# A change to a kernel

A Trainium2 kernel in raw Bass. Each change is traced through the code before it is run; then its result is given, and at the end why.

## The inputs

From the reference program:

~~~python
D_MODEL = 1024
BATCH = 1
SEQ = 512
DEPTH = 1
N_MEM = 256
HEAD_DIM = 64
A_HEADS = 8
A_WIDTH = A_HEADS * HEAD_DIM
IDX_HEADS = 4
IDX_DIM = 64
TOPK_MAX = 256
B_HEADS = 4
B_VDIM = 2 * HEAD_DIM
B_WIDTH = B_HEADS * B_VDIM
MIX_WIDTH = A_WIDTH + B_WIDTH
IN_SIZES = (A_WIDTH, HEAD_DIM, HEAD_DIM, IDX_HEADS * IDX_DIM, IDX_DIM, IDX_HEADS,
            2 * B_HEADS * HEAD_DIM, 2 * B_HEADS * HEAD_DIM, B_WIDTH)
IN_COLS = sum(IN_SIZES)
X_HEADS = 4
X_HEAD_DIM = D_MODEL // X_HEADS
D_FF = 2816
CONV_W = 3
ROPE_THETA = 10000.0
EPS = 1e-6
Q_BLOCK = 128
HG_HEADS = 8
HG_DIM = 128
HG_WIDTH = HG_HEADS * HG_DIM
HG_CHUNK = 32
MLA_HEADS = 8
QK_NOPE = 128
QK_ROPE = 64
QK_DIM = QK_NOPE + QK_ROPE
V_DIM = 128
Q_LORA = 3 * D_MODEL // 8
KV_LORA = D_MODEL // 4
MLA_WIDTH = MLA_HEADS * V_DIM
N_BRANCH = 2
IN_SPLITS = (HG_WIDTH, HG_WIDTH, HG_WIDTH, HG_WIDTH,
             Q_LORA, KV_LORA, QK_ROPE, MLA_WIDTH,
             N_BRANCH * D_MODEL)
IN_COLS_2 = sum(IN_SPLITS)
def setup_inputs(seed=0):
    out = dict(first_inputs(seed))
    for name, value in second_inputs(seed + 1).items():
        if name != "x":
            out[name + "_2"] = value
    return out
def setup_inputs(seed=0):
    import zlib
    import numpy as np
    out = dict(_drawn_inputs(seed))
    spreads = {}
    factors = {'g_qa': 8.0,
     'g_ka': 8.0,
     'g_qb': 4.534,
     'g_kb': 4.815,
     'lam_q1': 6.18,
     'lam_k1': 8.0,
     'g_xattn': 8.0,
     'g_mem': 8.0,
     'g_xq': 8.0,
     'g_xk': 8.0,
     'g_ffn': 3.823,
     'conv_b': 5.629,
     'norm_g_2': 7.658,
     'b_gate_2': 8.0,
     'lb_logits_2': 8.0,
     'hg_norm_g_2': 29.887,
     'q_a_g_2': 8.0,
     'kv_a_g_2': 8.0,
     'final_norm_g_2': 7.716,
     'lam_k2': 2.925}
    for name, (base, spread) in spreads.items():
        noise = np.random.default_rng([zlib.crc32(name.encode()), seed]).standard_normal(out[name].shape)
        drawn = base * np.exp(spread * noise) if base else spread * noise
        out[name] = __import__('jax').numpy.asarray(drawn.astype(out[name].dtype))
    for name, factor in factors.items():
        out[name] = (out[name] * factor).astype(out[name].dtype)
    return out
~~~

## The kernel

This version passes the check below. Parts that the changes do not touch are left out, as marked.

~~~python
import math
from contextlib import ExitStack
import concourse.bass as bass
from concourse import mybir
F32 = mybir.dt.float32
F32R = mybir.dt.float32r
I32 = mybir.dt.int32
ALU = mybir.AluOpType
ACT = mybir.ActivationFunctionType
AX = mybir.AxisListType
P = 128
D = 1024
DC = D // P
SEQ = 512
TB = SEQ // P
N_MEM = 256
MB = N_MEM // P
BANKS = 8
BANK = 512
EPS = 1e-6
# ... lines 21 to 24 left out
X_HEADS, X_HEAD = 4, 256
D_FF = 2816
FC = D_FF // P
CONV_W = 3
LAMBDA_INIT = 0.8 - 0.6 * math.exp(-0.3 * 0)
HG_HEADS, HG_CHUNK = 8, 32
MLA_HEADS, NOPE, PE_DIM, V_DIM = 8, 128, 64, 128
Q_LORA, KV_LORA = 384, 256
# ... lines 33 to 38 left out
class Weights:
    RAW, SPLIT, SIZE = 2, 3, 2048
    def __init__(self, nc, ctx):
        sb = lambda name, n, dt: ctx.enter_context(nc.sbuf_tensor(name, [P, n, self.SIZE], dt))
# ... lines 43 to 45 left out
        sem = lambda name: ctx.enter_context(nc.semaphore(name))
# ... lines 47 to 50 left out
        self.tiles = []
# ... lines 52 to 57 left out
        before = self.need[-self.RAW] if len(self.tiles) >= self.RAW else 0
        self.tiles.append((chunks, cols, pieces))
        self.need.append(before + 16 * len(pieces))
    def plan_rows(self, w, k_chunks, col_tiles, per=4):
# ... lines 62 to 68 left out
    def view(self, ring, i, slots):
        kn, n, _ = self.tiles[i]
        return ring[:, i % slots, 0:kn * n].rearrange("p (k n) -> p k n", k=kn)
    def load_upto(self, sp, last):
        while self.n_loaded <= min(last, self.last()):
# ... lines 74 to 77 left out
            for k, c0, n, src in self.tiles[i][2]:
                dst = raw[:, :, :] if k is None else raw[:, k, c0:c0 + n]
                if k is not None and len(src.shape) == 3:
                    dst = dst.rearrange("p (h c) -> p h c", h=src.shape[1])
                sp.dma_start(dst, src).then_inc(self.loaded[i % self.RAW], 16)
            self.n_loaded += 1
    def round_upto(self, act, last):
        while self.n_rounded <= min(last, self.last()):
            i = self.n_rounded
            act.wait_ge(self.loaded[i % self.RAW], self.need[i])
            if i >= self.SPLIT:
                act.wait_ge(*self.used_at[i - self.SPLIT])
            act.activation(self.view(self.hi, i, self.SPLIT), self.view(self.raw, i, self.RAW),
                           ACT.Copy).then_inc(self.rounded, 1)
            self.n_rounded += 1
    def split_upto(self, pool, last):
        while self.n_split <= min(last, self.last()):
            i = self.n_split
            pool.wait_ge(self.rounded, i + 1)
            pool.tensor_tensor(self.view(self.lo, i, self.SPLIT), self.view(self.raw, i, self.RAW),
                               self.view(self.hi, i, self.SPLIT).bitcast(F32),
                               ALU.subtract).then_inc(self.split, 1)
            self.n_split += 1
# ... lines 101 to 106 left out
    def release(self, ins, sem=None, value=None):
        if sem is None:
            self.n_used += 1
            ins.then_inc(self.used, 1)
            sem, value = self.used, self.n_used
        self.used_at.append((sem, value))
class Core:
    def __init__(self, nc, ctx):
        self.nc = nc
        self.w = Weights(nc, ctx)
        self.bank = [ctx.enter_context(nc.psum_tensor(f"bank{i}", [P, BANK], F32))
                     for i in range(BANKS)]
        sem = lambda name: ctx.enter_context(nc.semaphore(name))
        self.ready = sem("product_ready")
        self.freed = sem("product_read")
# ... lines 122 to 126 left out
    def sem(self, name):
        self.n_sems += 1
        s = self.nc.alloc_semaphore(name=f"{name}_{self.n_sems}")
        self.sems.append(s)
        return s
# ... lines 132 to 135 left out
    def bank_of(self, g):
        return self.bank[self.first_bank + g % (BANKS - self.first_bank)]
# ... lines 138 to 141 left out
    def products_by_rows(self, pe, g, *args, **kw):
        for g in self.product_steps(pe, g, *args, **kw):
            pass
        return g
    def product_steps(self, pe, g, k_chunks, col_tiles, rows=TB, per=4, x0=0, columns=None):
# ... lines 147 to 176 left out
    def copy_steps(self, act, g, k_chunks, jobs, rows=TB, per=4):
# ... lines 178 to 180 left out
        for target, tiles in jobs:
            at = 0
# ... lines 183 to 197 left out
    def copy_group(self, act, g, dst, n):
        self.wait_group(act, g)
        act.activation(dst, self.bank_of(g)[:, 0:n], ACT.Copy).then_inc(self.freed, 1)
    def products_by_columns(self, pe, g, k_chunks, cols, x0=0, columns=None):
        hi, lo = self.w.take(pe, k_chunks, cols)
        for c in range(cols // P):
            self.wait_bank(pe, g)
            for k in range(k_chunks):
                if columns is not None and c == 0:
                    pe.wait_ge(columns.remainder, k + 1)
# ... lines 208 to 216 left out
    def stage(self, ctx, first_bank=0):
        self.first_bank = first_bank
        self.groups_at_start = self.groups
        self.tile0 = self.w.n_taken
        return ctx.enter_context(self.nc.Block())
    def ahead(self, n_tiles):
        return self.tile0 + n_tiles - 1 + self.w.SPLIT - 1
    def stream(self, block, n_tiles, moves=()):
        last = self.ahead(n_tiles)
        moved = self.sem("moved") if moves else None
        @block.sync
        def _(sp):
            for dst, src in moves:
                sp.dma_start(dst, src).then_inc(moved, 16)
            self.w.load_upto(sp, last + self.w.RAW)
            if moves:
                sp.wait_ge(moved, 16 * len(moves))
        @block.gpsimd
        def _(pool):
            self.w.split_upto(pool, last)
    def wait_group(self, eng, g):
        eng.wait_ge(self.ready, self.groups_at_start + g + 1)
def paced(steps, rounds):
    for _ in steps:
        for _round in range(rounds):
            yield
def together(*generators):
    running = list(generators)
    while running:
        running = [g for g in running if next(g, running) is not running]
        yield
class Turn:
    def __init__(self, eng, sem):
        self.eng, self.sem, self.n = eng, sem, 0
# ... lines 251 to 257 left out
def transfer(core, block, moves):
    if not moves:
        return
    moved = core.sem("moved")
    @block.sync
    def _(sp):
        for dst, src in moves:
            sp.dma_start(dst, src).then_inc(moved, 16)
# ... lines 266 to 277 stand in the diff
        if norm is not None:
# ... lines 279 to 300 stand in the diff
        act.wait_ge(self.mean, 1)
        act.activation(self.rms, self.ss, ACT.Sqrt).then_inc(self.rooted, 1)
    def scalar(self, act):
        if self.norm is not None:
            self.scalar_norm(act)
        self.scalar_round(act)
    def scalar_round(self, act):
        for c in range(self.chunks):
            act.wait_ge(self.turned, c + 1)
            act.activation(self.core.xh[:, self.x0 + c, 0:self.rows * P],
                           self.bank(c)[:, 0:self.rows * P], ACT.Copy,
                           scale=1.0 if self.gain is None else self.gain[:, c:c + 1])\
               .then_inc(self.rounded, 1)
    def vector_norm(self, dve):
        dve.wait_ge(self.squared, self.rows)
        dve.tensor_scalar(self.ss, self.ss, 1.0 / self.width, EPS, ALU.mult, ALU.add)\
           .then_inc(self.mean, 1)
        dve.wait_ge(self.rooted, 1)
        dve.reciprocal(self.rstd, self.rms).then_inc(self.mean, 1)
        dve.wait_ge(self.mean, 2)
        for tb in range(self.rows):
            dve.tensor_scalar(self.y[:, tb, 0:self.width], self.src[:, tb, :],
                              self.rstd[:, tb:tb + 1], None, ALU.mult).then_inc(self.scaled, 1)
    def vector(self, dve):
        if self.norm is not None:
            self.vector_norm(dve)
        self.vector_split(dve)
    def vector_split(self, dve):
        for c in range(self.chunks):
            dve.wait_ge(self.rounded, c + 1)
            hi = self.core.xh[:, self.x0 + c, 0:self.rows * P].bitcast(F32)
            lo = self.core.xl[:, self.x0 + c, 0:self.rows * P]
            bank = self.bank(c)[:, 0:self.rows * P]
            if self.gain is None:
                dve.tensor_tensor(lo, bank, hi, ALU.subtract).then_inc(self.remainder, 1)
            else:
                dve.scalar_tensor_tensor(lo, bank, self.gain[:, c:c + 1], hi,
                                         ALU.mult, ALU.subtract).then_inc(self.remainder, 1)
def to_columns(core, *args, **kw):
    with ExitStack() as ctx:
        block = core.stage(ctx)
        columns = Columns(core, *args, **kw)
        @block.tensor
        def _(pe):
            columns.tensor(pe)
        @block.scalar
        def _(act):
            columns.scalar(act)
        @block.vector
        def _(dve):
            columns.vector(dve)
class RowNorm:
    def __init__(self, core, x, y, small, gain=None):
        self.core, self.x, self.y, self.gain = core, x, y, gain
        self.added, self.at_start = core.freed, core.groups_at_start
        self.ss, self.mean, self.rms, self.rstd = (
            small[:, 0:8], small[:, 8:12], small[:, 12:16], small[:, 16:20])
        self.warm = small[:, 20:21]
        self.squared, self.halfway, self.meaned, self.rooted, self.inverse, self.scaled = (
            core.sem(n) for n in ("squared", "halfway", "mean", "rooted", "inverse", "scaled"))
    def scalar(self, act, half):
        for tb in range(TB):
# ... lines 363 to 365 left out
            act.activation(self.y[:, tb, cols], self.x[:, tb, cols], ACT.Square,
                           accum_out=self.ss[:, g:g + 1]).then_inc(self.squared, 1)
# ... lines 368 to 385 left out
    def vector_scale(self, dve, tb):
        dve.wait_ge(self.rooted, tb + 1)
        rstd = self.rstd[:, tb:tb + 1]
# ... lines 389 to 396 left out
def add_groups(core, dve, target, norm=None):
    for g in range(2 * TB):
        half, tb = divmod(g, TB)
# ... lines 400 to 410 left out
def turn_heads(core, moves, gains=None, transfers=()):
    with ExitStack() as ctx:
        turned, by_act, by_dve = (core.sem(n) for n in ("turned", "copied_act", "copied_dve"))
        block = core.stage(ctx)
        transfer(core, block, transfers)
        @block.tensor
        def _(pe):
            for g, (src, blocks, _) in enumerate(moves):
                if g >= BANKS:
                    pe.wait_ge((by_act, by_dve)[g % 2], (g - BANKS) // 2 + 1)
                for tb in range(blocks):
                    ins = pe.transpose(core.bank[g % BANKS][:, tb * P:(tb + 1) * P], src(tb),
                                       core.ident[:, :])
                ins.then_inc(turned, 1)
        @block.scalar
        def _(act):
            for g in range(0, len(moves), 2):
                act.wait_ge(turned, g + 1)
                act.activation(moves[g][2], core.bank[g % BANKS][:, 0:moves[g][1] * P], ACT.Copy,
                               scale=1.0 if gains is None or gains[g] is None else gains[g]).then_inc(by_act, 1)
        @block.vector
        def _(dve):
            for g in range(1, len(moves), 2):
                dve.wait_ge(turned, g + 1)
                dve.tensor_scalar(moves[g][2], core.bank[g % BANKS][:, 0:moves[g][1] * P],
                                  1.0 if gains is None or gains[g] is None else gains[g], None, ALU.mult)\
                   .then_inc(by_dve, 1)
def attention(core, units, scale, buf, beside=None, transfers=()):
    probs, turned_sb, small = buf
# ... lines 440 to 446 left out
    with ExitStack() as ctx:
# ... lines 448 to 451 left out
        block = core.stage(ctx, first_bank=0 if beside is None else 6)
        more = beside or {}
        if "tiles" not in more:
            transfer(core, block, transfers)
        @block.tensor
        def _(pe):
            other = more["tensor"](pe) if "tensor" in more else iter(())
            for i in range(n + 3):
# ... lines 460 to 479 left out
                if 0 <= j < n:
                    _, keys, _, values, width, _ = units[j]
# ... lines 482 to 492 left out
        if "tiles" in more:
            core.stream(block, more["tiles"], moves=transfers)
        @block.vector
        def _(dve):
            turn = Turn(dve, finish_step)
            other = more["vector"](dve) if "vector" in more else iter(())
            for i in range(n + 3):
                if i < n:
# ... lines 501 to 504 left out
                    dve.tensor_tensor_reduce(
                        out=probs[:, i % P_SLOTS, 0:keys], in0=S[i % S_RING][:, 0:keys], in1=bias,
                        scale=scale(i) if callable(scale) else scale, scalar=-3.0e38,
# ... lines 508 to 523 left out
        def _(act):
            other = more["scalar"](act) if "scalar" in more else iter(())
            for i in range(n + 3):
                j = i - 2
                if 0 <= j < n:
# ... lines 529 to 532 left out
                    act.activation(turned_sb[:, j % T_SLOTS, 0:keys], T[j % T_RING][:, 0:keys],
                                   ACT.Copy).then_inc(turned_copied, 1)
                if i < n:
# ... lines 536 to 538 left out
                    act.activation(p, p, ACT.Exp, bias=peak[:, i:i + 1],
                                   accum_out=sums[:, i:i + 1]).then_inc(weights_ready, 1)
# ... lines 541 to 543 left out
def add_product(core, source, target, norm=None, final=None):
    with ExitStack() as ctx:
        block = core.stage(ctx)
        columns = Columns(core, *source[0], **source[1])
        rows_norm = RowNorm(core, target, *norm, gain=final and final[0]) if norm else None
        @block.tensor
        def _(pe):
            columns.tensor(pe)
            core.products_by_rows(pe, 0, DC, HALVES, columns=columns)
        if final is None:
            core.stream(block, 4)
        else:
            gain, gain_source, out, out_stored = final
            gain_in = core.sem("gain_in")
            @block.sync
            def _(sp):
                sp.dma_start(gain, gain_source).then_inc(gain_in, 16)
                core.w.load_upto(sp, core.ahead(4) + core.w.RAW)
                for tb in range(TB):
                    sp.wait_ge(rows_norm.scaled, tb + 1)
                    sp.dma_start(out[:, tb, :], rows_norm.y[:, tb, :]).then_inc(out_stored, 16)
                sp.wait_ge(out_stored, 16 * TB)
            @block.gpsimd
            def _(pool):
                core.w.split_upto(pool, core.ahead(4))
        @block.scalar
        def _(act):
            columns.scalar(act)
            core.w.round_upto(act, core.tile0 + 3)
            if rows_norm is not None:
                rows_norm.scalar(act, 0)
            core.w.round_upto(act, core.ahead(4))
            if rows_norm is not None:
                rows_norm.scalar(act, 1)
        @block.vector
        def _(dve):
            columns.vector(dve)
# ... lines 581 to 586 stand in the diff
    x1, x2 = v[:, :, :, 0:HALF], v[:, :, :, HALF:HEAD]
    wide = lambda a: a.unsqueeze(2).to_broadcast([P, rows, heads, HALF])
    t1 = t1[:, 0:rows * heads * HALF].rearrange("p (t h d) -> p t h d", t=rows, h=heads)
    t2 = t2[:, 0:rows * heads * HALF].rearrange("p (t h d) -> p t h d", t=rows, h=heads)
    turn.wait()
    turn(dve.tensor_tensor(t1, x2, wide(sb), ALU.mult))
    turn(dve.tensor_tensor(t2, x1, wide(sa), ALU.mult))
    turn(dve.tensor_tensor(x1, x1, wide(ca), ALU.mult))
# ... lines 595 to 598 left out
    done(dve.tensor_tensor(x2, x2, t2, ALU.add))
    done.wait()
def plan_weights(w, t):
    w.plan_rows(t["w_in"], DC, IN_TILES)
    for name in ("w_xk", "w_xv", "w_out", "w_xq", "w_xo"):
        w.plan_rows(t[name], DC, HALVES)
    for c in range(FC // 2):
        for c0 in (c * 2 * P, D_FF + c * 2 * P):
            w.plan_rows(t["w_ffn_in"], DC, ((c0, 2 * P),), per=DC)
    for k0 in range(0, FC, 4):
        w.plan_rows(t["w_ffn_out"][k0 * P:min(FC, k0 + 4) * P, :], min(4, FC - k0), HALVES)
    w.plan_rows(t["w_in_2"], DC, [(c, 2 * P) for c in range(HQ, HI, 2 * P)], per=DC)
    w.plan_rows(t["w_in_2"], DC, ((HI, 512), (HI + 512, 512)))
    w.plan_rows(t["w_in_2"], DC, ((HZ, 512), (HZ + 512, 512)))
# ... lines 613 to 626 left out
def two_blocks(nc, t, out, x_saved, y_saved, columns_saved, stop=None):
    ctx = ExitStack()
    with ctx:
        sb = lambda name, shape, dt=F32: ctx.enter_context(nc.sbuf_tensor(name, shape, dt))
        core = Core(nc, ctx)
# ... lines 632 to 635 left out
        columns = sb("column_vectors", [P, 160])
        trig = sb("trig", [P, 2, 2 * TB * HALF])
        small = sb("small", [P, 160])
# ... lines 639 to 642 left out
        out_stored = ctx.enter_context(nc.semaphore("out_stored"))
        def view(at, *dims):
            n = 1
            for d in dims:
                n *= d
            a = arena[:, at:at + n]
            if len(dims) == 2:
                return a.rearrange("p (a b) -> p a b", a=dims[0])
            return a
        g_mix, g_xattn, g_mem, g_ffn, g_second = (columns[:, 8 * i:8 * i + 8] for i in range(5))
        conv_w, conv_b = columns[:, 40:106], columns[:, 106:128]
        q_a_gain, kv_a_gain, lb_logits = columns[:, 128:131], columns[:, 131:133], columns[:, 133:149]
# ... lines 655 to 670 left out
        with ExitStack() as c:
# ... lines 672 to 677 left out
            def _(sp):
                core.w.load_upto(sp, 1)
                sp.wait_ge(made, 1)
                at = 0
# ... lines 682 to 689 left out
                at = 0
# ... lines 691 to 737 left out
            def _(pe):
                pe.wait_ge(made, 5)
                pe.wait_ge(loaded, 16 * N_LOADS)
                pe.transpose(core.bank[0][:, 0:P], rows_v[:, 0, :], ident[:, :])
                pe.transpose(core.bank[0][:, P:2 * P], rows_v[:, 1, :], ident[:, :]).then_inc(turned, 1)
# ... lines 743 to 823 left out
        with ExitStack() as c:
            squared, meaned, rooted, step = (core.sem(s) for s in ("squared", "mean", "rooted", "step"))
            rotated, twice, turned, copied, mem_in = (core.sem(s) for s in (
# ... lines 827 to 851 left out
            def _(sp):
                core.w.load_upto(sp, core.tile0 + 9)
                sp.wait_ge(meaned, 7)
                sp.dma_start(mem, t["mem"].rearrange("l (t p) d -> p (l t) d", p=P)).then_inc(mem_in, 16)
                core.w.load_upto(sp, core.ahead(10) + core.w.RAW)
                sp.wait_ge(mem_in, 16)
            @block.gpsimd
            def _(pool):
                core.w.split_upto(pool, core.ahead(10))
            @block.scalar
            def _(act):
                columns.scalar(act)
                for j, target in enumerate(targets):
# ... lines 865 to 876 left out
                    for i in {1: (0,), 2: (1,), 3: (2, 3)}.get(j, ()):
                        n, at = TB * normed_heads[i][1], i % 2 * 32
# ... lines 879 to 887 left out
            def _(dve):
# ... lines 889 to 891 left out
                def finish(j):
                    src, heads = normed_heads[j]
                    n, at = TB * heads, j % 2 * 32
# ... lines 895 to 910 left out
                for j in range(4):
                    src, heads = normed_heads[j]
                    mean = small[:, j % 2 * 32:j % 2 * 32 + TB * heads]
# ... lines 914 to 925 left out
        with ExitStack() as c:
            scored, rectified, step, summed = (core.sem(s) for s in ("scored", "rectified", "step", "summed"))
            block = core.stage(c)
            columns = Columns(core, mem, g_mem, rows=MB, norm=(mem_scratch, small), first_bank=4,
                              bank_wait=lambda pe, c_: pe.wait_ge(rectified, 4 + c_ + 1))
# ... lines 931 to 997 left out
        def memory_product(target, vector, scalar=None):
# ... lines 999 to 1018 left out
        for b in range(TB):
            keys = (b + 1) * P
            for h in range(B_HEADS):
                first = view(11264, 2, P)[:, h % 2, :]
                target = mix[:, b, 512 + h * P:512 + (h + 1) * P]
# ... lines 1024 to 1046 left out
        def norm_steps(dve):
# ... lines 1048 to 1054 left out
            dve.tensor_scalar(mean_b, mean_b, 1.0 / P, EPS, ALU.mult, ALU.add).then_inc(mean_step, 1)
# ... lines 1056 to 1058 left out
            dve.reciprocal(rstd_b, rms_b).then_inc(normed_b, 1)
# ... lines 1060 to 1072 left out
        def key_square_steps(act):
            for i in range(MB * X_HEADS):
# ... lines 1075 to 1077 left out
                act.activation(squares_k[:, i % 4, :], kN[:, tb, h * X_HEAD:(h + 1) * X_HEAD],
                               ACT.Square, accum_out=mean_k[:, i:i + 1]).then_inc(squared_k, 1)
# ... lines 1080 to 1083 left out
            act.activation(rms_k, mean_k, ACT.Sqrt).then_inc(rooted_k, 1)
            yield
        def key_norm_steps(dve):
# ... lines 1087 to 1093 left out
            dve.reciprocal(rstd_k, rms_k).then_inc(normed_k, 1)
# ... lines 1095 to 1109 left out
                units.append(([(qaT[half, h // 2, b * P:(b + 1) * P], kaT[half, 0:keys])], keys, bias,
                              lambda k: mixed[:, k, HEAD:2 * HEAD], HEAD,
                              weighted(mix[:, b, h * HEAD:(h + 1) * HEAD])))
        attention(core, units, HEAD ** -0.5, buffers, transfers=[(x, x_rows)],
                  beside=memory_product(vN, lambda dve: together(norm_steps(dve), key_norm_steps(dve)),
                                        lambda act: together(square_steps(act), key_square_steps(act))))
        normed = view(0, TB, D)
        add_product(core, ((mix,), {}), x, norm=(normed, small))
# ... lines 1118 to 1134 stand in the diff
        with ExitStack() as c:
            squared, meaned, rooted, scaled = (core.sem(s) for s in ("squared", "mean", "rooted", "scaled"))
            block = core.stage(c)
            columns = Columns(core, normed, g_xattn)
            @block.tensor
            def _(pe):
                columns.tensor(pe)
                core.products_by_rows(pe, 0, DC, HALVES, columns=columns)
            core.stream(block, 4)
            @block.scalar
            def _(act):
                columns.scalar(act)
                for g in range(2 * TB):
                    half, tb = divmod(g, TB)
                    if tb == 0:
                        core.w.round_upto(act, core.tile0 + 2 * half + 3)
                    core.wait_group(act, g)
                    for i in range(2):
                        at = tb * X_HEADS + 2 * half + i
                        act.activation(squares[:, g, i * X_HEAD:(i + 1) * X_HEAD],
                                       core.bank_of(g)[:, i * X_HEAD:(i + 1) * X_HEAD], ACT.Square,
                                       accum_out=q_mean[:, at:at + 1]).then_inc(squared, 1)
                act.wait_ge(meaned, 1)
                act.activation(q_rms, q_mean, ACT.Sqrt).then_inc(rooted, 1)
                core.w.round_upto(act, core.ahead(4))
            @block.vector
            def _(dve):
                columns.vector(dve)
                for g in range(2 * TB):
                    half, tb = divmod(g, TB)
                    dve.wait_ge(squared, 2 * g + 2)
                    dve.tensor_copy(qN[:, tb, half * 512:(half + 1) * 512], core.bank_of(g)[:, :])\
                       .then_inc(core.freed, 1)
                dve.tensor_scalar(q_mean, q_mean, 1.0 / X_HEAD, EPS, ALU.mult, ALU.add)\
                   .then_inc(meaned, 1)
                dve.wait_ge(rooted, 1)
                dve.reciprocal(q_scale, q_rms).then_inc(scaled, 1)
                dve.wait_ge(scaled, 1)
                dve.tensor_scalar(q_scale, q_scale, X_HEAD ** -0.5, None, ALU.mult).then_inc(scaled, 1)
        turn_heads(core, [(lambda tb, q=q: kN[:, tb, q * P:(q + 1) * P], MB, kT[:, q, :])
                          for q in range(DC)] +
                         [(lambda tb, q=q: qN[:, tb, q * P:(q + 1) * P], TB, qT[:, q, :])
                          for q in range(DC)],
                   gains=[xqk_gain[:, q % 2:q % 2 + 1] for q in range(DC)] + [None] * DC)
# ... lines 1179 to 1194 left out
        with ExitStack() as c:
# ... lines 1196 to 1201 left out
            def _(pe):
                columns.tensor(pe)
                for i in range(2 * PAIRS):
                    core.products_by_columns(pe, 2 * i, DC, 2 * P, columns=None if i else columns)
            core.stream(block, 2 * PAIRS)
            @block.scalar
            def _(act):
                columns.scalar(act)
                for i in range(PAIRS):
                    core.w.round_upto(act, core.tile0 + 2 * i + 2)
                    for k in range(2):
# ... lines 1213 to 1216 left out
                        act.activation(conv[:, k, :], core.bank[(4 * i + k) % BANKS][:, :], ACT.Identity,
                                       scale=conv_w[:, 2 * FC + ch:2 * FC + ch + 1],
# ... lines 1219 to 1249 left out
        with ExitStack() as c:
            rounded, remainder = core.sem("rounded"), core.sem("remainder")
# ... lines 1252 to 1295 left out
            def _(dve):
                for i, (k0, kn) in enumerate(K_GROUPS):
                    for k in range(kn):
                        dve.wait_ge(rounded, k0 + k + 1)
                        part = (slice(None), i % 2 * 4 + k)
                        dve.tensor_tensor(core.xl[part], hidden[:, k0 + k, :],
                                          core.xh[part].bitcast(F32), ALU.subtract)\
                           .then_inc(remainder, 1)
                add_groups(core, dve, x, rows_norm)
        if stop == "ffn":
            return finish_debug(core, x, out, out_stored)
        saved_rows = lambda a: a.rearrange("(t p) d -> p t d", p=P)
        Q, K, KI, KON, V = (view(4096 * i, n, 4096 // n) for i, n in enumerate((8, 8, 8, TB, TB)))
        scratch = view(20480, 6, SEQ)
        state = arena[:, 23552:23552 + HG_HEADS * P].rearrange("p (h v) -> p h v", h=HG_HEADS)
        with ExitStack() as c:
# ... lines 1312 to 1316 left out
            def _(pe):
                columns.tensor(pe)
                for i in range(8):
                    core.products_by_columns(pe, 2 * i, DC, 2 * P, columns=None if i else columns)
            core.stream(block, 8, moves=[(saved_rows(x_saved), x)])
            @block.scalar
            def _(act):
                columns.scalar(act)
                for g in range(16):
# ... lines 1326 to 1330 left out
                    dst = sigmoids[:, g % 2, :] if g < 8 else K[:, g - 8, :]
# ... lines 1332 to 1334 left out
            def _(dve):
                columns.vector(dve)
                for g in range(8):
                    dve.wait_ge(sigmoid, g + 1)
                    dve.tensor_tensor(Q[:, g, :], core.bank[g % BANKS][:, :], sigmoids[:, g % 2, :],
                                      ALU.mult).then_inc(core.freed, 1)
                for h in range(8):
                    dve.wait_ge(sigmoid, 8 + h + 1)
                    dve.tensor_scalar(K[:, h, :], K[:, h, :], lower[:, 8 + h:9 + h], lower[:, h:h + 1],
                                      ALU.mult, ALU.add).then_inc(core.freed, 1)
# ... lines 1345 to 1353 left out
            def _(pe):
                core.products_by_rows(pe, 0, DC, HALVES)
            @block.sync
            def _(sp):
                core.w.load_upto(sp, core.ahead(4) + core.w.RAW)
            @block.gpsimd
            def _(pool):
                pool.memset(keep, 1.0).then_inc(kept, 1)
                pool.wait_ge(kept, 1)
                k2 = keep.rearrange("p (n c) -> p n c", c=HG_CHUNK)
                pool.affine_select(out=k2, in_=k2, compare_op=ALU.not_equal, fill=0.0, base=0,
                                   pattern=[[0, SEQ // HG_CHUNK], [1, HG_CHUNK]], channel_multiplier=0)\
                    .then_inc(kept, 1)
                core.w.split_upto(pool, core.ahead(4))
# ... lines 1368 to 1422 left out
        turn_heads(core, [(lambda tb, h=h: K[:, h, tb * P:(tb + 1) * P], TB,
                           KON[:, :, h * P:(h + 1) * P]) for h in range(HG_HEADS)])
# ... lines 1425 to 1427 left out
        with ExitStack() as c:
# ... lines 1429 to 1433 left out
            def _(pe):
                for tb in range(TB):
# ... lines 1436 to 1452 left out
                    for n in range(C):
                        step = tb * C + n
                        rows = slice(n * HG_CHUNK, (n + 1) * HG_CHUNK)
# ... lines 1456 to 1472 left out
            def _(dve):
# ... lines 1474 to 1478 left out
                def mask(tb):
                    if tb >= 2:
                        dve.wait_ge(intra_done, HG_HEADS * (tb - 1))
                    for g in range(2):
                        dve.wait_ge(scores_in, 2 * tb + g + 1)
                        dst = intra[:, tb % 2, g * BANK:(g + 1) * BANK].rearrange("p (h s) -> p h s", h=4)
# ... lines 1485 to 1500 left out
            def _(act):
                for tb in range(TB):
                    for g in range(2):
                        act.wait_ge(out_ready, 2 * tb + g + 1)
                        act.activation(o[:, tb, g * BANK:(g + 1) * BANK], core.bank[2 + tb % 2 * 2 + g][:, :],
                                       ACT.Copy).then_inc(out_read, 1)
        def gated_product(target, gate_buf, norm=None, moves=()):
            with ExitStack() as c:
                gated, squared, meaned, rooted, normed = (core.sem(s) for s in (
# ... lines 1510 to 1512 left out
                mean, rms, rstd = small[:, 0:n], small[:, 32:32 + n], small[:, 64:64 + n]
                @block.tensor
                def _(pe):
                    core.products_by_rows(pe, 0, DC, HALVES)
                core.stream(block, 4, moves)
                @block.scalar
                def _(act):
                    if norm is not None:
                        for tb in range(TB):
                            act.activation(norm[1][:, tb, :], norm[0][:, tb, :], ACT.Square)\
                               .then_inc(squared, 1)
                        core.w.round_upto(act, core.tile0 + 2)
                        act.wait_ge(meaned, TB + 1)
                        act.activation(rms, mean, ACT.Sqrt).then_inc(rooted, 1)
                    for g in range(2 * TB):
# ... lines 1528 to 1530 left out
                        if g >= 2:
                            act.wait_ge(core.freed, core.groups_at_start + g - 1)
# ... lines 1533 to 1536 left out
                def _(dve):
                    if norm is not None:
                        for tb in range(TB):
                            dve.wait_ge(squared, tb + 1)
                            dve.tensor_reduce(mean[:, tb * HG_HEADS:(tb + 1) * HG_HEADS],
                                              norm[1][:, tb, :].rearrange("p (h d) -> p h d", d=P),
                                              AX.X, ALU.add).then_inc(meaned, 1)
                        dve.wait_ge(meaned, TB)
                        dve.tensor_scalar(mean, mean, 1.0 / P, EPS, ALU.mult, ALU.add)\
                           .then_inc(meaned, 1)
                        dve.wait_ge(rooted, 1)
                        dve.reciprocal(rstd, rms).then_inc(normed, 1)
                        dve.wait_ge(normed, 1)
                        for tb in range(TB):
                            xt = norm[0][:, tb, :].rearrange("p (h d) -> p h d", d=P)
                            r = rstd[:, tb * HG_HEADS:(tb + 1) * HG_HEADS].unsqueeze(2)\
# ... lines 1553 to 1555 left out
                    for g in range(2 * TB):
                        dve.wait_ge(gated, g + 1)
                        tt = target(g % TB, g // TB)
                        gate = gate_buf[:, g % 2, :].rearrange("p (h d) -> p h d", d=P)
                        dve.tensor_tensor(tt, tt, gate, ALU.mult).then_inc(core.freed, 1)
        def rows_of(a):
            return lambda tb, half: a[:, tb, half * 512:(half + 1) * 512]\
                .rearrange("p (h d) -> p h d", d=P)
        borrowed = [(part[:, 0:LORA_CHUNKS, :].bitcast(F32), columns_saved[i])
                    for i, part in enumerate((core.xh, core.xl))]
        gated_product(rows_of(o), view(8192, 2, 512), norm=(o, view(0, TB, D)),
                      moves=[(saved, part) for part, saved in borrowed])
# ... lines 1568 to 1613 stand in the diff
        y_b = qnT
        x = view(14848, TB, D)
        units = []
        for b in range(TB):
            keys = (b + 1) * P
            q_tok = slice(b * P, (b + 1) * P)
            for h in range(MLA_HEADS):
                half = slice((h % 2) * HEAD, (h % 2 + 1) * HEAD)
# ... lines 1622 to 1626 left out
        attention(core, units, (NOPE + PE_DIM) ** -0.5, (view(18944, 3, BANK), view(20480, 2, BANK), small),
                  transfers=[(x, saved_rows(x_saved))] + borrowed)
        gates = arena[:, 4096:12288].rearrange("p (n t d) -> p n t d", n=2, t=TB)
        gate_bias = view(12288, 2 * D)
        y_a = view(18944, TB, D)
        gated_product(lambda tb, half: y_b[:, 4 * half:4 * half + 4, tb * P:(tb + 1) * P],
                      view(4096, 2, 512))
        with ExitStack() as c:
            biased, gated = core.sem("biased"), core.sem("gated")
            block = core.stage(c)
            @block.tensor
            def _(pe):
                core.products_by_rows(pe, 0, DC, [(0, 512)] * 4)
            bias_in = core.sem("bias_in")
# ... lines 1641 to 1648 stand in the diff
                core.w.split_upto(pool, core.ahead(8))
            @block.vector
            def _(dve):
                dve.wait_ge(bias_in, 16)
                for g in range(4 * TB):
                    c_, tb = divmod(g, TB)
                    core.wait_group(dve, g)
                    dve.tensor_tensor(gates[:, c_ // 2, tb, c_ % 2 * 512:(c_ % 2 + 1) * 512],
                                      core.bank[g % BANKS][:, :], gate_bias[:, c_ * 512:(c_ + 1) * 512],
                                      ALU.add).then_inc(core.freed, 1)
            @block.scalar
            def _(act):
                for g in range(4 * TB):
                    c_, tb = divmod(g, TB)
                    if tb == 0:
                        core.w.round_upto(act, core.tile0 + 2 * c_ + 3)
                    act.wait_ge(core.freed, core.groups_at_start + g + 1)
                    part = gates[:, c_ // 2, tb, c_ % 2 * 512:(c_ % 2 + 1) * 512]
                    act.activation(part, part, ACT.Sigmoid).then_inc(gated, 1)
                core.w.round_upto(act, core.ahead(8))
        def gate_product(branch, source, **kw):
            with ExitStack() as c:
                step = core.sem("step")
                block = core.stage(c)
                columns = Columns(core, source, **kw)
                @block.tensor
                def _(pe):
                    columns.tensor(pe)
                    core.products_by_rows(pe, 0, DC, HALVES, columns=columns)
                core.stream(block, 4)
                @block.scalar
                def _(act):
                    columns.scalar(act)
                    core.w.round_upto(act, core.ahead(4))
                @block.vector
                def _(dve):
                    columns.vector(dve)
                    for g in range(2 * TB):
                        core.wait_group(dve, g)
                        part = (slice(None), branch, g % TB, slice(g // TB * 512, (g // TB + 1) * 512))
                        dve.tensor_tensor(gates[part], core.bank[g][:, :], gates[part], ALU.mult)\
                           .then_inc(core.freed, 1)
                        if branch:
                            first = (part[0], 0) + part[2:]
                            dve.wait_ge(core.freed, core.groups_at_start + g + 1)
                            dve.tensor_tensor(gates[first], gates[first], gates[part], ALU.add)\
                               .then_inc(step, 1)
        gate_product(0, y_a, gain=hg_gain.to_broadcast([P, HG_HEADS]))
        gate_product(1, y_b, by_head=True)
        add_product(core, ((gates[:, 0],), {}), x, norm=(view(0, TB, D), small),
                    final=(view(12288, D), t["final_norm_g_2"].partition_broadcast(P),
                           out.rearrange("l (t p) d -> p (l t) d", p=P), out_stored))
        assert core.w.n_taken == len(core.w.tiles)
def finish_debug(core, x, out, out_stored):
    with ExitStack() as c:
        block = core.stage(c)
        @block.sync
        def _(sp):
            sp.dma_start(out.rearrange("l (t p) d -> p (l t) d", p=P), x).then_inc(out_stored, 16)
            sp.wait_ge(out_stored, 16)
INPUTS = ("x mem positions g_mix w_in g_qa g_ka g_qb g_kb lam_q1 lam_k1 lam_q2 lam_k2 w_out g_xattn "
# ... lines 1710 to 1716 stand in the diff
    from concourse.bass_utils import run_bass_kernel_spmd as _run
    nc = _bacc.Bacc("TRN2", target_bir_lowering=False, num_devices=1)
    arrays, aps = {}, {}
    for name in INPUTS:
        a = _np.ascontiguousarray(inputs[name])
        arrays[f"in_{name}"] = a
        ap = nc.dram_tensor(f"in_{name}", a.shape, mybir.dt.from_np(a.dtype), kind="ExternalInput").ap()
        is_matrix = name.startswith("w_")
# ... lines 1725 to 1727 left out
    y_saved = nc.dram_tensor("y_saved", (SEQ, D), F32, kind="Internal").ap()
    columns_saved = [nc.dram_tensor(name, (P, LORA_CHUNKS, SEQ), F32, kind="Internal").ap()
                     for name in ("rounded_saved", "remainder_saved")]
    two_blocks(nc, aps, out, x_saved, y_saved, columns_saved, stop=STOP)
    r = _run(nc, [arrays], core_ids=[0])
    return r.results[0]["out"]
~~~

## The check

Each version is built for the chip and then run in the instruction-level simulator with its race detector on. The run must end, and the outputs must be finite and agree with the reference within bounds. A version can fail by a data race, a semaphore race, a deadlock, NaN or inf, wrong values, a read of memory that it has not written, or a refusal by the build. The simulator fills memory that was never written with NaN and refuses most reads of bytes that still belong to an earlier tile.

## Change 1, to the kernel above

~~~diff
--- before.py
+++ after.py
@@ -266,12 +266,12 @@
         sp.wait_ge(moved, 16 * len(moves))
 class Columns:
     def __init__(self, core, src, gain=None, rows=TB, norm=None, width=D, x0=0, by_head=False,
-                 first_bank=0, bank_wait=None, norm_waits=()):
+                 first_bank=0, bank_wait=None, rows_ready=None):
         self.core, self.src, self.gain, self.rows, self.width = core, src, gain, rows, width
         self.x0, self.by_head, self.norm, self.chunks = x0, by_head, norm, width // P
         self.bank = lambda c: core.bank[(first_bank + c) % BANKS]
         self.bank_wait = bank_wait
-        self.norm_waits = norm_waits
+        self.rows_ready = rows_ready
         self.turned, self.rounded, self.remainder = (core.sem(n) for n in (
             "turned", "rounded", "remainder"))
         self.y = src
@@ -279,22 +279,21 @@
             self.squared, self.mean, self.rooted, self.scaled = (core.sem(n) for n in (
                 "squared", "mean", "rooted", "scaled"))
             self.y, small = norm
+            self.rows_ready = (self.scaled, 0)
             self.ss, self.rms, self.rstd = (small[:, 4 * i:4 * i + rows] for i in range(3))
     def tensor(self, pe):
         for c in range(self.chunks):
             if self.bank_wait is not None:
                 self.bank_wait(pe, c)
             for tb in range(self.rows):
-                if self.norm is not None and c == 0:
-                    pe.wait_ge(self.scaled, tb + 1)
+                if self.rows_ready is not None and c == 0:
+                    pe.wait_ge(self.rows_ready[0], self.rows_ready[1] + tb + 1)
                 rows_in = self.y[:, c, tb * P:(tb + 1) * P] if self.by_head \
                     else self.y[:, tb, c * P:(c + 1) * P]
                 ins = pe.transpose(self.bank(c)[:, tb * P:(tb + 1) * P], rows_in,
                                    self.core.ident[:, :])
             ins.then_inc(self.turned, 1)
     def scalar_norm(self, act):
-        for sem, value in self.norm_waits:
-            act.wait_ge(sem, value)
         for tb in range(self.rows):
             act.activation(self.y[:, tb, 0:self.width], self.src[:, tb, :], ACT.Square,
                            accum_out=self.ss[:, tb:tb + 1]).then_inc(self.squared, 1)
@@ -581,6 +580,32 @@
             if final is not None:
                 dve.wait_ge(gain_in, 16)
             add_groups(core, dve, target, rows_norm)
+class LowRank:
+    def __init__(self, core, small, g0, rows, gain, x0, first_bank, at):
+        self.core, self.g0, self.rows, self.width = core, g0, rows, rows.shape[2]
+        self.squared, self.meaned, self.rooted, self.inverse = (
+            core.sem(s) for s in ("squared", "mean", "rooted", "inverse"))
+        self.ss, self.rms, self.rstd = (small[:, at + 4 * i:at + 4 * i + 4] for i in range(3))
+        self.columns = Columns(core, rows, gain, width=self.width, x0=x0,
+                               first_bank=first_bank,
+                               rows_ready=(core.freed, core.groups_at_start + g0))
+    def square(self, act, tb):
+        self.core.wait_group(act, self.g0 + tb)
+        act.activation(self.rows[:, tb, :], self.core.bank_of(self.g0 + tb)[:, 0:self.width],
+                       ACT.Square, accum_out=self.ss[:, tb:tb + 1]).then_inc(self.squared, 1)
+    def root(self, act):
+        act.wait_ge(self.meaned, 1)
+        act.activation(self.rms, self.ss, ACT.Sqrt).then_inc(self.rooted, 1)
+    def scale(self, dve):
+        dve.wait_ge(self.squared, TB)
+        dve.tensor_scalar(self.ss, self.ss, 1.0 / self.width, EPS, ALU.mult, ALU.add)\
+           .then_inc(self.meaned, 1)
+        dve.wait_ge(self.rooted, 1)
+        dve.reciprocal(self.rstd, self.rms).then_inc(self.inverse, 1)
+        dve.wait_ge(self.inverse, 1)
+        for tb in range(TB):
+            dve.tensor_scalar(self.rows[:, tb, :], self.core.bank_of(self.g0 + tb)[:, 0:self.width],
+                              self.rstd[:, tb:tb + 1], None, ALU.mult).then_inc(self.core.freed, 1)
 def rope(dve, turn, x, heads, tables, t1, t2, rows=TB, done=None):
     ca, cb, sa, sb = tables
     v = x.rearrange("p t (h d) -> p t h d", h=heads)
@@ -1118,17 +1143,6 @@
         if stop == "mixer":
             return finish_debug(core, x, out, out_stored)
         kT = view(10240, DC, N_MEM)
-        def rows_product(n_tiles, k_chunks, target, tiles, moves=()):
-            with ExitStack() as c:
-                block = core.stage(c)
-                @block.tensor
-                def _(pe):
-                    core.products_by_rows(pe, 0, k_chunks, tiles)
-                core.stream(block, n_tiles, moves)
-                @block.scalar
-                def _(act):
-                    for _step in core.copy_steps(act, 0, k_chunks, ((target, tiles),)):
-                        pass
         qN, qT = view(14336, TB, D), view(0, DC, SEQ)
         q_mean, q_rms, q_scale = small[:, 64:80], small[:, 80:96], small[:, 104:120]
         squares = view(4096, 2 * TB, BANK)
@@ -1568,46 +1582,73 @@
         core.recycle()
         qnT, knT, vN = view(0, 8, SEQ), view(4096, 8, SEQ), view(8192, TB, D)
         qpT, kpT = view(12288, 4, SEQ), view(14336, SEQ)
-        cN = view(14848, TB, Q_LORA + KV_LORA + PE_DIM)
+        q_rows, kv_rows = view(17664, TB, Q_LORA), view(14848, TB, KV_LORA)
+        kr, kr_twice = view(15872, TB, PE_DIM), view(21760, TB, P)
         qpN = view(17664, TB, 8 * PE_DIM)
         t1, t2 = view(19712, 1024), view(20736, 1024)
-        kr_twice = view(21760, TB, P)
-        rows_product(4, DC, cN, ((0, 384), (384, 320)), moves=[(saved_rows(y_saved), o)])
-        to_columns(core, cN[:, :, 0:Q_LORA], q_a_gain, norm=(view(17664, TB, Q_LORA), small),
-                   width=Q_LORA)
-        to_columns(core, cN[:, :, Q_LORA:Q_LORA + KV_LORA], kv_a_gain,
-                   norm=(view(17664, TB, KV_LORA), small), width=KV_LORA, x0=3)
         with ExitStack() as c:
-            rotated = core.sem("rotated")
+            rotated, kr_in, y_moved = (core.sem(s) for s in ("rotated", "kr_in", "y_moved"))
             block = core.stage(c)
+            q_part = LowRank(core, small, 0, q_rows, q_a_gain, 0, 0, 0)
+            kv_part = LowRank(core, small, TB, kv_rows, kv_a_gain, 3, 4, 12)
             @block.tensor
             def _(pe):
-                g = core.products_by_columns(pe, 0, 3, 4 * NOPE)
+                g = core.products_by_rows(pe, 0, DC, ((0, Q_LORA), (Q_LORA, KV_LORA + PE_DIM)))
+                q_part.columns.tensor(pe)
+                g = core.products_by_columns(pe, g, 3, 4 * NOPE, columns=q_part.columns)
+                kv_part.columns.tensor(pe)
+                pe.wait_ge(kv_part.columns.remainder, 2)
                 g = core.products_by_columns(pe, g, 3, 4 * NOPE)
                 g = core.products_by_rows(pe, g, 3, ((0, 8 * PE_DIM),))
                 g = core.products_by_columns(pe, g, 2, 8 * NOPE, x0=3)
                 core.products_by_rows(pe, g, 2, HALVES, x0=3)
-            core.stream(block, 6)
+            @block.sync
+            def _(sp):
+                sp.dma_start(saved_rows(y_saved), o).then_inc(y_moved, 16)
+                core.w.load_upto(sp, core.ahead(10) + core.w.RAW)
+                sp.wait_ge(y_moved, 16)
+            @block.gpsimd
+            def _(pool):
+                core.w.split_upto(pool, core.ahead(10))
             @block.scalar
             def _(act):
+                core.w.round_upto(act, core.tile0 + 3)
+                for tb in range(TB):
+                    q_part.square(act, tb)
+                q_part.root(act)
+                core.w.round_upto(act, core.tile0 + 5)
+                for tb in range(TB):
+                    kv_part.square(act, tb)
+                    act.activation(kr[:, tb, :], core.bank_of(TB + tb)[:, KV_LORA:KV_LORA + PE_DIM],
+                                   ACT.Copy).then_inc(kr_in, 1)
+                kv_part.root(act)
+                q_part.columns.scalar_round(act)
+                act.wait_ge(core.freed, core.groups_at_start + 2 * TB)
                 places = [(qnT[:, h, :], 0 if h < 4 else 1) for h in range(8)]
                 places += [(qpN[:, tb, :], 2) for tb in range(TB)]
                 places += [(knT[:, h, :], 3) for h in range(8)]
                 places += [(vN[:, tb, 512 * half:512 * (half + 1)], 4 + half)
                            for half in range(2) for tb in range(TB)]
-                for g, (dst, tile) in enumerate(places):
-                    core.w.round_upto(act, core.tile0 + tile + 2)
-                    core.wait_group(act, g)
-                    act.activation(dst, core.bank[g % BANKS][:, :], ACT.Copy).then_inc(core.freed, 1)
-                core.w.round_upto(act, core.ahead(6))
+                for i, (dst, tile) in enumerate(places):
+                    if i == 4:
+                        kv_part.columns.scalar_round(act)
+                    if i == 12:
+                        act.wait_ge(y_moved, 16)
+                    core.w.round_upto(act, core.tile0 + 4 + tile + 2)
+                    core.copy_group(act, 2 * TB + i, dst, 512)
+                core.w.round_upto(act, core.ahead(10))
             @block.vector
             def _(dve):
                 turn = Turn(dve, rotated)
-                kr = cN[:, :, Q_LORA + KV_LORA:]
+                q_part.scale(dve)
+                dve.wait_ge(kr_in, TB)
+                kv_part.scale(dve)
+                q_part.columns.vector_split(dve)
+                kv_part.columns.vector_split(dve)
                 rope(dve, turn, kr, 1, plain_tables(1), t1, t2)
                 for half in range(2):
                     turn(dve.tensor_copy(kr_twice[:, :, half * HEAD:(half + 1) * HEAD], kr))
-                dve.wait_ge(core.freed, core.groups_at_start + 12)
+                dve.wait_ge(core.freed, core.groups_at_start + 2 * TB + 12)
                 rope(dve, turn, qpN, 8, plain_tables(1), t1, t2)
         turn_heads(core, [(lambda tb, q=q: qpN[:, tb, q * P:(q + 1) * P], TB, qpT[:, q, :])
                           for q in range(4)] + [(lambda tb: kr_twice[:, tb, :], TB, kpT)])
@@ -1641,8 +1682,9 @@
             @block.sync
             def _(sp):
                 sp.dma_start(gate_bias, over_partitions(t["b_gate_2"])).then_inc(bias_in, 16)
+                core.w.load_upto(sp, core.tile0 + 5)
+                sp.dma_start(y_a, saved_rows(y_saved)).then_inc(bias_in, 16)
                 core.w.load_upto(sp, core.ahead(8) + core.w.RAW)
-                sp.dma_start(y_a, saved_rows(y_saved)).then_inc(bias_in, 16)
                 sp.wait_ge(bias_in, 32)
             @block.gpsimd
             def _(pool):
@@ -1710,7 +1752,7 @@
           "g_mem w_xq w_xk w_xv w_xo g_xq g_xk g_ffn w_ffn_in conv_w conv_b w_ffn_out norm_g_2 w_in_2 "
           "b_gate_2 lb_logits_2 hg_norm_g_2 q_a_g_2 w_uq_2 kv_a_g_2 w_ukv_2 w_proj_a_2 w_proj_b_2 "
           "w_out_2 final_norm_g_2").split()
-STOP = None
+STOP = "full"
 def kernel(**inputs):
     import numpy as _np
     import concourse.bacc as _bacc
~~~

### Trace

**Step 1. The hunks.**
- `Columns`: `norm_waits` goes and `rows_ready` comes. With `norm`, it is `(self.scaled, 0)`. `tensor` waits for base + tb + 1 at c == 0.
- New class `LowRank`: squares and scales straight from product banks. It increments `core.freed` and uses `small[:, at:at+12]`.
- `rows_product` is removed.
- Low-rank stage: three blocks become one of 10 weight tiles. `cN` becomes `q_rows` 17664..19200, `kv_rows` 14848..15872 and `kr` 15872..16128. The y move and the pool split are written out.
- Gate stage: the `y_a` DMA moves ahead of most weight loads, behind `load_upto(core.tile0 + 5)`. It still increments `bias_in`.
- `STOP = "full"`.

**Step 2. `Columns` with a norm.** The wait becomes `scaled >= 0 + tb + 1`, the same numbers as before. The one `norm=` call printed with extra keywords passes `first_bank` and `bank_wait`, not `norm_waits`. Callers in left-out lines are not judged.

**Step 3. First eight groups.** `products_by_rows` makes groups 0..3 (384 wide, banks 0..3) and 4..7 (320 wide, banks 4..7). ACT rounds to tile0+3, which needs tile0 used. It then squares groups 0..3 into `q_rows`. DVE waits `squared >= 4` before its first scale, so the junk squares in `q_rows` are ordered before the DVE overwrite, and the two engines never read one bank together. `small` columns are 0:12 and 12:24, which are disjoint. The statistics pass through `meaned`, `rooted` and `inverse`, each waited.

**Step 4. Can the q transposes hit a bank still read?** PE waits `freed >= start+1` for tb 0 and `start+4` by tb 3. Bank 0 gets row block 0 after DVE has read group 0. Banks 1 and 2 are written only after `start+4`. Group 8 goes back to bank 0, where the transpose of chunk 0 sits. The printed `pe.wait_ge(columns.remainder, k + 1)` at c == 0 holds the k = 0 matmul until DVE has split chunk 0. Groups 9..11 come after remainder 3. Closed.

**Step 5. The kv half.** Does the ACT copy of `kr` from banks 4..7 collide with the DVE scale? `dve.wait_ge(kr_in, TB)` stands before `kv_part.scale`, so all four copies are done. The kv transposes go to banks 4 and 5 after `freed` reaches start+5..start+8. `pe.wait_ge(kv_part.columns.remainder, 2)` precedes group 12 in bank 4. xh chunks 0..2 are overwritten only after `turned`, which PE raises after the eight products that read them. Matmuls complete in program order by the Trainium skill's TensorE page, so those reads are finished.

**Step 6. Deadlock?** ACT does q squares, q root, kv squares with copies, kv root, q round, the wait for `start+8`, copies i = 0..3, kv round at i == 4, then the rest. DVE does q scale, kv scale, q split, kv split. PE groups 8..11 need q remainder 3, which needs the q round before copy 0. The kv transposes follow groups 8..11 on PE and need only DVE scales already due. The kv split needs the kv round at i == 4, after copies of groups 8..11 that PE has made. At i = 20, tile0+10 needs tile0+7 used, so group 27 needs `freed >= start+20`. ACT has freed 8 + 20 by then. No cycle.

**Step 7. `freed` has two producers.** DVE makes increments 1..8. ACT waits `start + 2 * TB` before its first increment. The PE waits of 5..8 can therefore only be met by DVE. The later DVE wait of start+20 means copies 0..11, including all `qpN`. Closed.

**Step 8. Arena reuse.** `qpN` 17664..19712 overlaps `q_rows`. Its first copy waits for group 16, after the q transposes on PE. `t1` begins at 19712, past `q_rows`. `kr` is ordered by `kr_in`. The address of `o` is not printed. `act.wait_ge(y_moved, 16)` before i == 12 guards `knT` at 4096..8192, but the exact overlap cannot be confirmed. Tile use is 4 + 1 + 1 + 1 + 1 + 2 = 10, matching `ahead(10)`.

**Step 9. Gate stage: what does `dve.wait_ge(bias_in, 16)` now prove?** The two DMAs on SP both carry `.then_inc(bias_in, 16)`: `gate_bias` first, `y_a` second. DVE waits for 16 only. Before the change, `y_a` followed `load_upto(core.ahead(8) + core.w.RAW)`, up to tile0+11. With two raw slots, the last load follows the split of tile0+9, hence use of tile0+6, hence third-column-tile products and later. Groups 8 and up need banks freed by DVE, and DVE frees only after passing its `bias_in` wait. The second increment was thus ordered behind the wait.

**Step 10. Does `load_upto(core.tile0 + 5)` keep that order?** The previous stage had 4 tiles, so its stream loaded through its tile0+3+2+2 = tile0+7, which is this stage's tile0+3. Only tile0+4 and tile0+5 remain. Lines 74 to 77 are left out. Two-slot raw reuse requires splits of tile0+2 and tile0+3. Rounding tile0+3 needs `used_at[tile0]`, which PE supplies from groups 0..3 in empty banks. ACT rounds to tile0+3 at g = 0, before its `freed` wait. Nothing in that chain involves DVE or `bias_in`. SP can issue `y_a` while the bias DMA is in flight and DVE sits at its wait.

**Step 11. Could one queue save it?** The Trainium skill's DMA page says completion is not FIFO per issuing engine, and that two DMAs in flight on one semaphore can reach the threshold before the first has landed. `bias_in >= 16` can be met by `y_a` increments, wholly or mixed, with `gate_bias` unfinished. The final `sp.wait_ge(bias_in, 32)` is sound but does not help DVE's first `tensor_tensor`. The `y_a` bytes 18944..23040 themselves touch neither gates, `gate_bias` nor x, so that buffer is fine.

**Step 12. `STOP = "full"`.** The printed comparisons are with "mixer" and "ffn", and neither matches. The run goes to the end.

**Step 13. Weighing.** The rewritten low-rank stage holds on the printed lines. The moved `y_a` DMA leaves DVE's wait for 16 open to increments from two unordered DMAs. An early read of `gate_bias` would be the consequence, but the ambiguous wait comes first. The forecast is a semaphore race on `bias_in`. The remaining doubt is whether the check treats two DMAs of one queue as ordered.

Verdict before the run: it fails with a semaphore race (chance of passing: 17 in 100).

### Result

The version failed with a semaphore race.

~~~text
SemaphoreRace: SP (I-12389) increments semaphore 145:bias_in_191 from 16 to 32 and is not ordered after DVE (I-12424)'s wait for it >= 16, which can be met by SP (I-12384) (incremented it to 16) and also by this update: on hardware the wait may pass after either.
~~~

## Trying a fix

Steps 9 to 11 found this fault: I-12424 is DVE's `dve.wait_ge(bias_in, 16)`, I-12384 the `gate_bias` DMA and I-12389 the moved `y_a` DMA. The repair must order the second increment after the first; an SP wait does so without another semaphore.

~~~diff
--- before.py
+++ after.py
@@ -1684,4 +1684,5 @@
                 sp.dma_start(gate_bias, over_partitions(t["b_gate_2"])).then_inc(bias_in, 16)
                 core.w.load_upto(sp, core.tile0 + 5)
+                sp.wait_ge(bias_in, 16)
                 sp.dma_start(y_a, saved_rows(y_saved)).then_inc(bias_in, 16)
                 core.w.load_upto(sp, core.ahead(8) + core.w.RAW)
~~~

SP now issues the `y_a` DMA only once `bias_in` has reached 16, which the `gate_bias` DMA alone supplies. The second increment therefore follows everything that DVE's wait counts. The new wait depends on no compute engine, so it adds no cycle, and the totals of 16 and 32 stay. `y_a` is still issued before the remaining weight loads. A wrong value or a later race in the rewritten low-rank stage could still show, but its printed lines hold. A pass is likely. Chance of passing: 91 in 100.

The patched version passed the check.

The pass confirms that the added wait removes the race; the patched version was not run on a chip. It cures the fault but adds more order than needed: SP issues `y_a` and the later weight loads only after `gate_bias` has landed. "The repair must order the second increment after the first" is false: a separate semaphore for `y_a` would also do. The rewritten low-rank stage was not tested alone.

## Why change 1 failed

For a wait for at least a count, an increment it did not count is safe when ordered after the wait or after the increments that it counted; the check's message applies this. Before the change, the freed banks ordered the `y_a` increment after DVE's wait. A chip is exposed too: by the Trainium skill's DMA page, early engine increments of the later DMA can complete the count, so DVE could read stale `gate_bias`.

The trace in hindsight. The trace's forecast was right, and steps 9 to 11 decided it.

Two slips and one loose phrase do not affect it. Step 1: "three blocks become one" is false; the old code used four blocks there, one in `rows_product`, one in each of the two `to_columns` calls and one in the stage after them. Step 6: "ACT has freed 8 + 20 by then" is false; DVE made 8 increments and ACT 20, 28 in total. Step 9: "hence third-column-tile products and later" is loose; with two tiles per column tile, tile0+6 belongs to the fourth, groups 12 to 15, which follow those of the third.

Steps 9 and 10 assumed the raw-slot waits in left-out `load_upto` lines. Step 8 left the address of `o` open. The failing run settles the doubt of step 13 for this pair: the check does not take the `bias_in` increments of these two DMAs issued by SP, with no wait between them, as ordered. The low-rank stage stands unchanged in the patched version, so the check accepts it there.

To carry over. When a DMA is moved earlier, list every wait on the semaphore it increments. For each wait that does not count its increment, check that the increment is still ordered after the wait, or after the increments that the wait counts. The instructions that the DMA moved past may have been what gave that order.
